# A change to a kernel

A Trainium2 kernel in raw Bass. Each change is traced through the code before it is run; then its result is given, and at the end why.

## The inputs

From the reference program:

~~~python
D_MODEL = 2048
BATCH = 1
SEQ = 256
DEPTH = 1
MIX_WIDTH = D_MODEL
POOL_WIDTH = MIX_WIDTH // 2
POOL_WINDOWS = (2, 4, 8, 16)
POOL_GROUP = POOL_WIDTH // len(POOL_WINDOWS)
ATTN_WIDTH = MIX_WIDTH - POOL_WIDTH
HEAD_DIM = 128
N_HEADS = ATTN_WIDTH // HEAD_DIM
DILATED_PATTERNS = ((128, 1), (512, 4), (2048, 16))
MAX_WINDOW = max(w for w, _ in DILATED_PATTERNS)
Q_BLOCK = 128
IN_WIDTH = POOL_WIDTH + 3 * ATTN_WIDTH
D_FF = 4 * D_MODEL
NORM_EPS = 1e-6
N_BRANCH = 4
BRANCH_WIDTH = 512
EPS = 1e-6
N_MOD = 6
DA_HEADS = 4
DA_QK_DIM = 64
DA_V_DIM = 128
N_BUCKETS = 32
MAX_DISTANCE = 128
ML_HEADS = 4
ML_DIM = 128
ML_CONV = 4
GLA_HEADS = 4
GLA_DK = 64
GLA_DV = 128
GLA_RANK = 16
GLA_TAU = 16.0
CHUNK = 64
S5_CH = 16
S5_GROUPS = BRANCH_WIDTH // S5_CH
S5_STATE = 64
FFN_HIDDEN = -(-(8 * D_MODEL) // (3 * 256)) * 256
DA_QK_W = DA_HEADS * 2 * DA_QK_DIM
DA_V_W = DA_HEADS * DA_V_DIM
ML_W = ML_HEADS * ML_DIM
GLA_K_W = GLA_HEADS * GLA_DK
GLA_V_W = GLA_HEADS * GLA_DV
def setup_inputs(seed=0):
    out = dict(first_inputs(seed))
    for name, value in second_inputs(seed + 1).items():
        if name != "x":
            out[name + "_2"] = value
    return out
def setup_inputs(seed=0):
    import zlib
    import numpy as np
    out = dict(_drawn_inputs(seed))
    spreads = {}
    factors = {'ada_b_2': 3.315,
     'norm_g_2': 7.569,
     'gla_ba_2': 6.012,
     's5_a_re_2': 64.0,
     's5_a_im_2': 64.0,
     's5_log_dt_2': 64.0,
     's5_b_re_2': 64.0,
     's5_b_im_2': 64.0,
     's5_c_re_2': 64.0,
     's5_c_im_2': 64.0,
     's5_glu_b_2': 64.0,
     'b_gate_2': 36.443,
     'rel_bias_2': 7.784}
    for name, (base, spread) in spreads.items():
        noise = np.random.default_rng([zlib.crc32(name.encode()), seed]).standard_normal(out[name].shape)
        drawn = base * np.exp(spread * noise) if base else spread * noise
        out[name] = __import__('jax').numpy.asarray(drawn.astype(out[name].dtype))
    for name, factor in factors.items():
        out[name] = (out[name] * factor).astype(out[name].dtype)
    return out
~~~

## The kernel

This version passes the check below. Parts that the changes do not touch are left out, as marked.

~~~python
from contextlib import ExitStack
import numpy as np
import concourse.bass as bass
from concourse import mybir
F32 = mybir.dt.float32
F32R = mybir.dt.float32r
ALU = mybir.AluOpType
ACT = mybir.ActivationFunctionType
AX_X = mybir.AxisListType.X
P = 128
S = 256
D = 2048
KT = D // P
TT = S // P
EPS = 1e-6
NEG = -1e30
UK = 2
COLS = 512
FT = COLS // P
RAW = 4
LEAD = 4
# ... lines 22 to 27 left out
R_IN, R_OUT, R_MLP, R_IN2, R_GATE, R_OUT2, R_FFN = 0, 8, 12, 44, 56, 76, 80
# ... lines 29 to 33 left out
POOL_WINDOWS = (2, 4, 8, 16)
POOL_PAD = max(POOL_WINDOWS)
# ... lines 36 to 38 left out
IN_ORDER = (2, 4, 6, 3, 5, 1, 0, 7)
POOL_ORDER = (2, 3, 0, 1)
SCORES_AT = (25, 28, 31, 34, 41, 44, 47, 50)
TURN_LATER = 4
BR_HEADS = 4
DA_DIM = 64
DA_SCALE = float(DA_DIM) ** -0.5
N_BUCKETS, MAX_DISTANCE = 32, 128
# ... lines 47 to 60 left out
N_SMALL = 7
# ... lines 62 to 116 left out
VEC_COLS = (len(VEC_GROUPS) - 1) * P + VEC_ROWS[-1]
# ... lines 118 to 149 left out
    cols = [w[:, in2_col(c):in2_col(c) + COLS].reshape(UA // 2, WIDE_K, P, 2, WIDE_COLS).transpose(3, 0, 2, 1, 4) for c in WIDE]
    return np.stack(cols).reshape(len(WIDE), UA, P, UK, COLS)
def shape_constants():
# ... lines 153 to 155 left out
    for qt, (at, keys) in enumerate(((0, P), (P, S))):
# ... lines 157 to 160 left out
        c["count"][:, at:at + keys] = n
        c["dist"][:, at:at + keys] = np.where(n > 0, -d, NEG)
    j, t = np.arange(P)[:, None], np.arange(P)[None, :]
    for i, level in enumerate(GLA_LEVELS):
# ... lines 165 to 171 stand in the diff
    for h in range(BR_HEADS):
        c["rowsel"][h, h * P:(h + 1) * P] = 1.0
    n = S - 1 - np.arange(384)
    exact = N_BUCKETS // 2
    large = exact + (np.log(np.maximum(n, 1) / exact) / np.log(MAX_DISTANCE / exact) * (N_BUCKETS - exact)).astype(int)
    bucket = np.where(n < exact, n, np.minimum(large, N_BUCKETS - 1))
    for i in range(384):
        if n[i] >= 0:
            c["rowsel"][64 + bucket[i], i] = 1.0
# ... lines 181 to 195 stand in the diff
    ctx = ExitStack()
    def sb(name, shape, dt=F32):
        return ctx.enter_context(nc.sbuf_tensor(name, shape, dt))
    sem = {n: ctx.enter_context(nc.semaphore(n)) for n in SEMS}
    x_in = [ctx.enter_context(nc.semaphore(f"x_in{i}")) for i in range(4)]
    raw_landed = [ctx.enter_context(nc.semaphore(f"raw_landed{i}")) for i in range(RAW)]
    ada_landed = [ctx.enter_context(nc.semaphore(f"ada_landed{i}")) for i in range(ADA_RING)]
    drained = [sem["drained0"], sem["drained1"]]
    const = sb("const", [P, CONST_COLS])
    vecs = sb("vecs", [P, VEC_COLS])
    x = sb("x", [P, KT, S])
    hop = sb("hop_part", [P, KT, 2, S], F32R)
    hop_hi, hop_lo = hop[:, :, 0], hop[:, :, 1]
    hid_hi = sb("hid_hi_part", [P, 2, FT, S], F32R)
    hid_lo = sb("hid_lo_part", [P, 2, FT, S], F32R)
    w_raw = sb("w_raw", [P, RAW, UK, COLS])
    w_hi = sb("w_hi", [P, LEAD, UK, COLS], F32R)
# ... lines 213 to 215 left out
    ones = sb("ones", [P, P])
    var, std, rstd = (sb(n, [P, S]) for n in ("var", "std", "rstd"))
    cs = sb("cs", [P, KT])
# ... lines 219 to 222 left out
    gain_rows = arena[:, 71, 0:P]
    sums = sb("token_sums", [P, 6, TT, 4])
    tok_var, tok_guess, tok_inv = (sb(n, [P, 6 * TT]) for n in ("tok_var", "tok_guess", "tok_inv"))
# ... lines 226 to 228 left out
    lam_s = sb("lam_s", [P, 8])
    bias_all = sb("bias_table", [P, BR_HEADS])
    BROWS = slice(64, 64 + N_BUCKETS + 1)
    bias_table = bias_all[BROWS, :]
# ... lines 233 to 239 left out
    s5v = sb("s5v", [P, 16, 16])
# ... lines 241 to 243 left out
    bias_scratch = nc.dram_tensor("bias_scratch", [BR_HEADS, P, 384], F32, kind="Internal")
    PS = [ctx.enter_context(nc.psum_tensor(f"ps{i}", [P, 512], F32)) for i in range(8)]
    SETS = [(PS[0], PS[1]), (PS[2], PS[3])]
    def C(name, rows=P, lo=0, n=None):
        at, w = CONST[name]
        return const[0:rows, at + lo:at + (w if n is None else lo + n)]
    def vec(name, i=0, n=1):
        g, r, k = VEC[name]
        return vecs[:, g * P + r + i:g * P + r + i + n]
    def T(t, n=None):
        return arena[:, t, :] if n is None else arena[:, t:t + n, :]
# ... lines 255 to 281 left out
    def span(t, off, n):
        return arena[:, :, :].rearrange("p a b -> p (a b)")[:, t * S + off:t * S + off + n]
# ... lines 284 to 304 left out
    w_in, w_out, w_up, w_down = (units(a[n][0]) for n in ("w_in", "w_out", "w_up", "w_down"))
# ... lines 306 to 309 left out
    NORM_TILES, NORM_DST = {1: 8, 2: 8}, {1: 0, 2: 8}
    NORM_SQ, NORM_T = {1: 16, 2: 32}, {1: 0, 2: 8}
# ... lines 312 to 315 left out
    NORM_BANK = PS[4][:, 0:S]
    block = ctx.enter_context(nc.Block())
    @block.sync
    def _(sp):
        def load_x(i):
            k0, k1 = X_PIECES[i]
            sp.dma_start(T(XT + k0, k1 - k0), x_by_dim[:, k0:k1]).then_inc(x_in[i], 16)
        def load_tokens(c):
            sp.dma_start(x_tok[:, :, part(c)],
                         a["x"][0][:, part(c)].rearrange("(t p) d -> p t d", p=P)).then_inc(sem["tokens_in"], 16)
        def load(R, j, src, cond=True):
            if cond:
                sp.wait_ge(sem["lo_ready"], R * 8 + (j - RAW + 1))
            sp.dma_start(w_raw[:, j % RAW], src).then_inc(raw_landed[j % RAW], 16)
        def load_gate_rows(g):
            sp.wait_ge(sem["gate_bias"], g + 1)
            row = a["b_gate_2"][0][g // 4:g // 4 + 1, part(g % 4)]
            for at in (0, 32):
                sp.dma_start(gate_raw[at:at + 1, :], row).then_inc(sem["gate_rows_in"], 16)
        def ada(slots, j, g, col):
            for i, u in enumerate(slots):
                if u + ADA_AHEAD == j:
                    k = i % KT
                    more = (g if isinstance(g, int) else 1) + i // KT > 0 or k >= ADA_RING
                    if more:
                        sp.wait_ge(sem["ada_used"], (g + i // KT) * KT + (k - ADA_RING + 1))
                    sp.dma_start(span(ADA_SLOTS, (k % ADA_RING) * ADA_COLS, ADA_COLS),
                                 ada_w[k, :, col(i // KT)]).then_inc(ada_landed[k % ADA_RING], 16)
# ... lines 344 to 354 stand in the diff
                    continue
                ada(ADA_FIRST, 4 * UA * g + j, G_IN, ada_cols(G_IN))
                c = IN_ORDER[4 * g + j // UA]
                load(R_IN + 4 * g, j, w_in[j % UA, :, :, c * COLS:(c + 1) * COLS])
                if g == 0 and 5 <= j < 9:
                    load_tokens(j - 5)
                if (g, j) == (0, 9):
                    sp.dma_start(const[:], consts).then_inc(sem["const_in"], 16)
# ... lines 363 to 389 left out
        def load_small(q):
            sp.wait_ge(sem["lo_ready"], in2_before(3, q))
# ... lines 392 to 402 left out
                    sp.wait_ge(sem["lo_ready"], in2_before(c, q))
# ... lines 404 to 442 left out
        for t in range(TT):
            for c in range(4):
                sp.wait_ge(sem["res_ready"], 4 + 4 * t + c + 1)
                sp.dma_start(out[0, t * P:(t + 1) * P, part(c)], LAST_TOK[:, t, part(c)]).then_inc(sem["stored"], 16)
        sp.wait_ge(sem["stored"], 16 * 8)
    @block.tensor
    def _(pe):
        def mm(o, w, r, start=True, stop=True):
            return nc.tensor.matmul(o, w, r, start=start, stop=stop, skip_group_check=True)
        def unit(R, j, s, hi, lo, k0, first, last, ftiles=FT):
            pe.wait_ge(sem["lo_ready"], R * 8 + (j + 1))
            slot = j % LEAD
            for f in range(ftiles):
                o = SETS[s][f // 2][:, (f % 2) * S:(f % 2 + 1) * S]
                cols = slice(f * P, (f + 1) * P)
                for k in range(UK):
                    mm(o, w_hi[:, slot, k, cols], hi[:, k0 + k], start=first and k == 0 and f % 2 == 0, stop=False)
                    mm(o, w_hi[:, slot, k, cols], lo[:, k0 + k], start=False, stop=False)
                    m = mm(o, w_lo[:, slot, k, cols], hi[:, k0 + k], start=False, stop=last and k == UK - 1)
            m.then_inc(sem["unit_done"], 1)
# ... lines 463 to 475 stand in the diff
                for k in range(UK):
                    m = mm(o, w_lo[:, slot, k, cols], hop_hi[:, UK * j + k], start=False, stop=last and k == UK - 1)
            m.then_inc(sem["unit_done"], 1)
        def token_unit(R, j, s, hi, lo, k0, first, last):
            pe.wait_ge(sem["lo_ready"], R * 8 + (j + 1))
# ... lines 481 to 487 left out
            m.then_inc(sem["unit_done"], 1)
        def token_half(j, s, t, hi, lo, k0, first, last, keep=0):
# ... lines 490 to 512 left out
        def wide_chunk(c, between):
            for q in range(UA):
# ... lines 515 to 517 left out
                pe.wait_ge(sem["lo_ready"], in2_done(c, q))
                wh, wl = (flat(w[:, q % LEAD]).rearrange("p (k n) -> p k n", k=WIDE_K) for w in (w_hi, w_lo))
                for f in range(2):
                    o = SETS[i % 2][f]
                    cols = slice(f * P, (f + 1) * P)
                    for k in range(WIDE_K):
                        mm(o[:], wh[:, k, cols], flat(hop[:, k0 + k]), start=k0 + k == 0, stop=False)
# ... lines 525 to 536 stand in the diff
        def turn_chunk(n, c, src, banks):
            for f in range(FT):
                for t in range(TT):
                    m = nc.tensor.transpose(PS[banks[f // 2]][:, ((f % 2) * TT + t) * P:((f % 2) * TT + t + 1) * P],
                                            src[:, t, c * COLS + f * P:c * COLS + (f + 1) * P], ident)
            m.then_inc(sem["x_turned"], 1)
        def turn_hidden(src, m, sig, count):
            pe.wait_ge(sig, count)
# ... lines 545 to 570 left out
        def pool_product(groups, banks):
            pool_w = T(32, 8)
            pe.wait_ge(sem["pool_w_in"], 16)
            for g, bank in zip(groups, banks):
                pe.wait_ge(sem["pooled"], POOL_ORDER.index(g) + 1)
# ... lines 576 to 579 left out
                m.then_inc(sem["pool_psum"], 1)
        def first_mixer(u):
            if u == 14:
# ... lines 583 to 596 stand in the diff
                        pe.wait_ge(sem["bias_copied"], 1)
                    for p in ((0, 1, 2) if h == 0 else (3, 4) if h == 4 else ()):
                        stored(p)
# ... lines 600 to 612 left out
            if u == 57:
# ... lines 614 to 617 left out
                pool_product(POOL_ORDER[0:2], (4, 5))
            if u == 59:
                pe.wait_ge(sem["mod_ready"], G_IN + 1)
# ... lines 621 to 627 stand in the diff
            early_unit(q, 0, q == UA - 1)
            first_mixer(q)
        for p in range(1, 8):
            (token_chunk if IN_ORDER[p] >= 6 else chunk)(R_IN, UA * p, H_IN + p // 2, p % 2, between=first_mixer)
        def last_heads(u):
            if u in (1, 2):
                i = u - 1
                if i == 0:
                    stored(7)
                for h in range(2):
# ... lines 638 to 645 stand in the diff
                    if c == 0:
                        pe.wait_ge(sem["a_out"], HEADS // 2 + 2)
                    else:
                        pe.wait_ge(sem["xT_ready"], TURNED[3] + c)
# ... lines 650 to 664 left out
        def last_rows(q):
            if q == 3:
                pe.wait_ge(drained[1], H_MLP + 1)
                pe.wait_ge(sem["xT_ready"], TURNED[3] + 3)
# ... lines 669 to 692 left out
                    pe.wait_ge(sem["xT_ready"], KEPT[n] + b + 1)
# ... lines 694 to 696 left out
                m.then_inc(sem["x_turned"], 1)
        def turn_rest(n, c, src):
            pe.wait_ge(sem["rows_ready"], ROW_SETS[n] + c + 1)
            pe.wait_ge(sem["xT_ready"], KEPT[n] + STAGGER + 2 * (c - 1))
# ... lines 701 to 708 left out
                        pe.wait_ge(sem["lo_ready"], R * 8 + (q + 1))
                    elif q in (1, 3):
                        turn_rest(n, 2 + q // 2, src)
                    pe.wait_ge(sem["hop_ready"], HOP[n] + STAGGER * t + q + 1)
                    m = token_half(q, 0, t, hop_hi, hop_lo, UK * q, q == 0, False, keep=HELD[n])
                    if t == 1:
                        m.then_inc(sem["unit_done"], 1)
            for q in range(STAGGER, UA):
                pe.wait_ge(sem["hop_ready"], HOP[n] + UK * (q + 1))
# ... lines 718 to 731 left out
                        pe.wait_ge(sem["lo_ready"], R * 8 + (j0 + q + 1))
# ... lines 733 to 736 left out
                        m.then_inc(sem["unit_done"], 1)
                    elif k == UB - 1:
                        m.then_inc(sem["half_done"], 1)
# ... lines 740 to 744 left out
            nc.tensor.transpose(PS[bank][:, 0:P], gains[:], ident).then_inc(sem["gain_turned"], 1)
        def gain_steps(u):
            if u == 12:
                pe.wait_ge(sem["gain_ready"], 1)
                pe.wait_ge(sem["xT_ready"], KEPT[5] + 2 * STAGGER + 4)
# ... lines 750 to 755 left out
            pe.wait_ge(sem["lo_ready"], in2_done(3, q))
# ... lines 757 to 762 left out
            m.then_inc(sem["unit_done"], 2)
# ... lines 764 to 773 left out
                        pe.wait_ge(sem["gain_rows"], 1)
# ... lines 775 to 828 left out
                    mm(PS[4][:, 0:S], C("rowsel", BR_HEADS, h * P, P), T(40)[0:BR_HEADS, :]).then_inc(sem["m_bc"], 1)
# ... lines 830 to 879 left out
                m.then_inc(sem["g_out_psum"], 1)
# ... lines 881 to 889 left out
                pe.wait_ge(sem["s_bu"], 2 * t + part)
# ... lines 891 to 894 left out
            m.then_inc(sem["s_bu_psum"], 1)
# ... lines 896 to 902 left out
            pe.wait_ge(sem["s_x"], 2 * t + part + 1)
# ... lines 904 to 979 left out
            pe.wait_ge(sem["lo_ready"], R_OUT2 * 8 + (3 * UA + q + 1))
            m = token_half(3 * UA + q, 1, 0, hop_hi, hop_lo, UK * q, False, q == UA - 1)
        m.then_inc(sem["half_done"], 1)
        for q in range(UA - STAGGER, UA):
            m = token_half(3 * UA + q, 1, 1, hop_hi, hop_lo, UK * q, False, q == UA - 1)
            m.then_inc(sem["unit_done"], 1)
# ... lines 986 to 1010 left out
                pe.wait_ge(sem["gain_ready"], 2)
# ... lines 1012 to 1021 left out
    def _(act):
        def copy(o, i, scale=1.0):
            return nc.scalar.activation(o, i, ACT.Copy, scale=scale)
        def split(R, j, first=False, cols=COLS):
            act.wait_ge(raw_landed[j % RAW], (R * (8 // RAW) + j // RAW) * 16 + 16)
            if not first:
                act.wait_ge(sem["unit_done"], R * 8 + (j - LEAD + 1))
            copy(w_hi[:, j % LEAD, :, 0:cols], w_raw[:, j % RAW, :, 0:cols]).then_inc(sem["hi_ready"], 1)
        def held_split(R, j):
            act.wait_ge(raw_landed[j % RAW], (R * (8 // RAW) + j // RAW) * 16 + 16)
            copy(held(hid_hi, j), w_raw[:, j % RAW]).then_inc(sem["hi_ready"], 1)
# ... lines 1033 to 1038 left out
        def squares(n, g, src):
            nc.scalar.activation(T(NORM_SQ[n] + 4 * g, 4), T(src + 4 * g, 4), ACT.Square).then_inc(sem["sq_ready"], 1)
# ... lines 1041 to 1045 left out
            act.wait_ge(sem["tok_var"], k)
            cols = slice(TT * i, TT * (i + n))
            inverse_root(tok_guess[:, cols], tok_var[:, cols]).then_inc(sem["tok_guess"], 1)
        def evict_turned(n, c, banks, scale, bias=None):
            act.wait_ge(sem["x_turned"], TURNED[n] + c + 1)
# ... lines 1051 to 1057 left out
            m.then_inc(sem["xT_ready"], 1)
        chained = [0]
        def then(ins):
            chained[0] += 1
            ins.then_inc(sem["act_chain"], 1)
            act.wait_ge(sem["act_chain"], chained[0])
        def inverse_root(o, v):
            return nc.scalar.activation(o, v, ACT.Abs_reciprocal_sqrt)
        def norm(n):
            guess(n)
            for k in range(NORM_TILES[n]):
                act.wait_ge(sem["normed"], NORMED[n] + k + 1)
                copy(hop_hi[:, NORM_DST[n] + k], T(NORM_T[n] + k)).then_inc(sem["hop_hi"], 1)
        def hi_pair(n, b):
            act.wait_ge(sem["xT_ready"], TURNED[n] + b // 2 + 1)
            copy(hop_hi[:, 2 * b:2 * b + 2], T(XT + 2 * b, 2)).then_inc(sem["hop_hi"], 2)
        def guess(n):
            act.wait_ge(sem["var_ready"], n)
            inverse_root(std[:], var[:]).then_inc(sem["std_ready"], 1)
        DT, MAG, THR, SIN, HALF = 0, 1, 2, 3, 4
        act.wait_ge(sem["cleared"], 1)
        copy(tok_guess[:, 0:1], ones[:, 0:1])
        act.wait_ge(sem["vec_in"], 16)
        for b in range(KT // 2):
            for i, (k0, _) in enumerate(X_PIECES):
                if k0 == 2 * b:
                    act.wait_ge(x_in[i], 16)
# ... lines 1085 to 1094 stand in the diff
                    act.wait_ge(sem["tokens_in"], 64)
                m = token_square(SUM_X, u - 7, x_tok, (0, 4, 12, 38)[u - 7])
                if u == 10:
                    m.then_inc(sem["tok_sums"], 1)
# ... lines 1099 to 1112 stand in the diff
                nc.scalar.activation(s5v[:, SIN], s5v[:, THR], ACT.Sin)
                nc.scalar.activation(s5v[:, HALF], s5v[:, THR], ACT.Sin, scale=0.5).then_inc(sem["s_sin"], 1)
            for h in range(HEADS):
# ... lines 1116 to 1122 left out
                if u == SCORES_AT[h] + TURN_LATER:
# ... lines 1124 to 1126 left out
                    copy(span(49, CW * (h % 4), CW), PS[6][:, 0:CW]).then_inc(sem["a_probsT"], 1)
                if h < HEADS // 2 and u == SCORES_AT[h] + TURN_LATER + 1:
                    act.wait_ge(sem["a_out_psum"], h + 1)
                    copy(T(8 + h), PS[7][:, 0:S]).then_inc(sem["a_out"], 1)
            for i, first in enumerate((0, 2)):
                if u == (57, 59)[i]:
                    for g, bank in zip(POOL_ORDER[first:first + 2], ((4, 5), (6, 7))[i]):
                        act.wait_ge(sem["pool_psum"], POOL_ORDER.index(g) + 1)
                        for f in range(2):
# ... lines 1136 to 1145 stand in the diff
            if j == 61:
                norm(1)
        for j in range(4 * UA):
# ... lines 1149 to 1152 left out
            if j in (1, 2):
                act.wait_ge(sem["a_out_psum"], HEADS // 2 + j)
                copy(T(10 + 2 * j, 2), halves(PS[(7, 5)[j - 1]][:])).then_inc(sem["a_out"], 1)
# ... lines 1156 to 1167 left out
            if 0 <= b < 6:
                act.wait_ge(sem["unit_done"], R_OUT * 8 + 3 * UA + b + 1)
                hi_pair(3, b)
        def hidden_relu(s, H, m):
# ... lines 1172 to 1177 left out
            nc.scalar.activation(T(0, FT), T(0, FT), ACT.Square).then_inc(sem["hid_sq"], 1)
# ... lines 1179 to 1187 left out
                token_square(SUM_MLP, 3, x_tok, 40).then_inc(sem["tok_sums"], 1)
# ... lines 1189 to 1207 left out
            act.wait_ge(sem["s_spilled"], 16 * S5_TILES)
# ... lines 1209 to 1220 left out
            act.wait_ge(sem["tok_var"], k)
            cols = slice(TT * SUM_MID + t, TT * SUM_Y + t + 1, TT)
            inverse_root(tok_guess[:, cols], tok_var[:, cols]).then_inc(sem["tok_guess"], 1)
        def hi_half(n, t, b):
            cols = slice(t * P, (t + 1) * P)
            act.wait_ge(sem["xT_ready"], KEPT[n] + STAGGER * t + b + 1)
            copy(hop_hi[:, 2 * b:2 * b + 2, cols], T(XT + 2 * b, 2)[:, :, cols]).then_inc(sem["hop_hi"], 1)
        def act_rest_pair(n, c, gain, shift):
            act.wait_ge(sem["x_turned"], TURNED[n] + 2 * STAGGER + c - 1)
            act.wait_ge(sem["xT_ready"], KEPT[n] + 2 * STAGGER + 2 * (c - 2))
# ... lines 1231 to 1234 left out
            m.then_inc(sem["xT_ready"], 1)
        def hi_rest(n, b):
            act.wait_ge(sem["xT_ready"], KEPT[n] + 2 * STAGGER + b - 4 + 1)
            copy(hop_hi[:, 2 * b:2 * b + 2], T(XT + 2 * b, 2)).then_inc(sem["hop_hi"], 2)
# ... lines 1239 to 1246 left out
        def act_turned_half(n, t, b, gain, shift):
            act.wait_ge(sem["x_turned"], TURNED[n] + STAGGER * t + b + 1)
            act.wait_ge(sem["xT_ready"], KEPT[n] + STAGGER * t + b)
            for k in range(2 * b, 2 * b + 2):
                m = nc.scalar.activation(T(XT + k)[:, t * P:(t + 1) * P], PS[4 + b][:, (k % 2) * P:(k % 2 + 1) * P], ACT.Identity,
                                         scale=gain[:, k:k + 1], bias=mod[:, shift * KT + k:shift * KT + k + 1])
            m.then_inc(sem["xT_ready"], 1)
# ... lines 1254 to 1259 left out
        half_square(3, 0, 8).then_inc(sem["tok_sums"], 1)
# ... lines 1261 to 1269 left out
        half_square(3, 1, 28).then_inc(sem["tok_sums"], 1)
# ... lines 1271 to 1282 left out
            act.wait_ge(sem["unit_done"], in2_before(*ahead))
            if ahead[0] == 3:
                copy(small(w_hi, slot), small(w_raw, slot)).then_inc(sem["hi_ready"], 2)
            else:
                copy(w_hi[:, slot], w_raw[:, slot]).then_inc(sem["hi_ready"], 1)
# ... lines 1288 to 1291 left out
            act.wait_ge(sem["unit_done"], in2_done(c, q))
# ... lines 1293 to 1305 left out
                    act.wait_ge(sem["gain_turned"], 1)
                    copy(gain_rows[32:32 + KT, :], PS[4][32:32 + KT, 0:P]).then_inc(sem["gain_rows"], 1)
# ... lines 1308 to 1397 left out
                nc.scalar.activation(T(36, 4), T(36, 4), ACT.Silu).then_inc(sem["g_sig"], 1)
# ... lines 1399 to 1405 left out
                act.wait_ge(sem["g_out_psum"], 1)
                for b in range(2):
                    m = copy(T(2 * b, 2), halves(PS[6 + b][:]), scale=GLA_SCALE)
                m.then_inc(sem["g_out"], 1)
                act.wait_ge(sem["g_out"], 1)
# ... lines 1411 to 1416 left out
            act.wait_ge(sem["s_bu_psum"], 2 * t + part + 1)
            if t:
                if part:
                    act.wait_ge(sem["s_x"], 2 * t)
                else:
                    act.wait_ge(sem["s_first"], t)
            for b in range(2):
                m = copy(BU[part][:, 2 * b:2 * b + 2], halves(PS[4 + b][:]))
            m.then_inc(sem["s_bu"], 1)
# ... lines 1426 to 1478 left out
                    act.wait_ge(sem["unit_done"], (R_GATE + 15) * 8 + 30 + b + 1)
# ... lines 1480 to 1486 left out
            act.wait_ge(sem["tok_var"], k)
            inverse_root(tok_guess[:, col:col + n], tok_var[:, col:col + n]).then_inc(sem["tok_guess"], 1)
# ... lines 1489 to 1498 left out
                m.then_inc(sem["mix_read"], 1)
# ... lines 1500 to 1502 left out
        act.wait_ge(sem["half_done"], 3)
        mix_square(3, 0, span(67, 0, COLS)).then_inc(sem["mix_read"], 1)
# ... lines 1505 to 1509 left out
                             accum_out=sums[:, SUM_X, 0, 1:2]).then_inc(sem["tok_sums"], 1)
        row_guess(6, NEXT_COL[0])
        act.wait_ge(sem["unit_done"], R_FFN * 8)
        mix_square(3, 1, span(69, 0, COLS)).then_inc(sem["mix_read"], 1)
# ... lines 1514 to 1580 left out
    def _(dve):
        V = nc.vector
        steps = [0]
        def then(ins):
            steps[0] += 1
            ins.then_inc(sem["dve_chain"], 1)
            dve.wait_ge(sem["dve_chain"], steps[0])
# ... lines 1588 to 1616 left out
        def norm(n, src, gain, midway=None):
            dve.wait_ge(sem["sum_ready"], n)
            V.tensor_scalar(var[:], NORM_BANK, 1.0 / (NORM_TILES[n] * P), EPS, ALU.mult, ALU.add).then_inc(sem["var_ready"], 1)
            dve.wait_ge(sem["std_ready"], n)
            then(newton(rstd[:], var[:], std[:]))
            tiles, dst, lag = NORM_TILES[n], NORM_DST[n], 1
            for i in range(tiles + lag):
                if midway is not None and i == 4:
                    midway()
                if i < tiles:
                    stt(T(NORM_T[n] + i), src(i), gain(i), rstd[:], ALU.mult, ALU.mult).then_inc(sem["normed"], 1)
                k = i - lag
                if k >= 0:
                    dve.wait_ge(sem["hop_hi"], HOP[n] + k + 1)
                    V.tensor_tensor(hop_lo[:, dst + k], T(NORM_T[n] + k), hop_hi[:, dst + k].bitcast(F32),
                                    ALU.subtract).then_inc(sem["hop_ready"], 1)
        def lo_pair(n, b):
            dve.wait_ge(sem["hop_hi"], HOP[n] + 2 * (b + 1))
            V.tensor_tensor(hop_lo[:, 2 * b:2 * b + 2], T(XT + 2 * b, 2), hop_hi[:, 2 * b:2 * b + 2].bitcast(F32),
                            ALU.subtract).then_inc(sem["hop_ready"], 2)
# ... lines 1637 to 1644 left out
        dve.sem_inc(drained[0], 1)
        dve.sem_inc(drained[1], 1)
        dve.sem_inc(sem["cleared"], 1)
        def by_token(ap, tiles):
            return ap.unsqueeze(1).to_broadcast([P, tiles, S])
        for b in range(KT // 2):
            dve.wait_ge(sem["hop_hi"], 2 * (b + 1))
            for k in range(2 * b, 2 * b + 2):
                m = stt(hop_lo[:, k], T(XT + k), vec("norm_mix_g", k), hop_hi[:, k].bitcast(F32), ALU.mult, ALU.subtract)
# ... lines 1654 to 1669 stand in the diff
        def ada(slots, j, g):
            for i, u in enumerate(slots):
                if u == j:
# ... lines 1673 to 1694 left out
        def first_mixer(u):
            for h in range(HEADS):
                s, stat = span(46, CW * (h % 2), CW), st[:, h % 2]
                if u == SCORES_AT[h]:
# ... lines 1699 to 1702 left out
                    stt(s, C("dist"), slope / A_SCALE, PS[4][:, 0:CW], ALU.mult, ALU.add).then_inc(sem["a_masked"], 1)
# ... lines 1704 to 1718 left out
        def scaled_chunk(p):
            dve.wait_ge(sem["unit_done"], R_IN * 8 + UA * (p + 1))
            if IN_ORDER[p] >= 6:
                for t in range(TT):
                    m = V.tensor_scalar(T(4 * IN_ORDER[p], 4)[:, :, t * P:(t + 1) * P],
                                        SETS[p % 2][t][:].rearrange("p (h d) -> p h d", h=4), inverse(SUM_X, t), None, ALU.mult)
                m.then_inc(drained[p % 2], 1)
                return
            for b in range(2):
                m = V.tensor_tensor(T(4 * IN_ORDER[p] + 2 * b, 2), halves(SETS[p % 2][b][:]), by_token(inv0, 2), ALU.mult)
            m.then_inc(drained[p % 2], 1)
        DT, MAG, THR, SIN, HALF, COS, RE, IM, DEN, FRE, FIM, T0, T1, K = range(14)
        are, aim = vec("s5_a_re_2", 0, 16), vec("s5_a_im_2", 0, 16)
# ... lines 1732 to 1738 stand in the diff
            then(V.tensor_scalar(v(K), v(K), -ROUND, None, ALU.add))
            for part in TWO_PI:
                then(stt(v(THR), v(K), -part, v(THR), ALU.mult, ALU.add))
            V.tensor_scalar(v(THR), v(THR), -PI_BELOW, PI_BELOW, ALU.max, ALU.min).then_inc(sem["s_trig"], 1)
        def s5_discrete():
            dve.wait_ge(sem["s_sin"], 1)
# ... lines 1745 to 1769 left out
        def s5_powers(levels):
            for l in levels:
# ... lines 1772 to 1779 left out
                then(V.tensor_tensor(c1, c1, v(T0), ALU.subtract))
                then(stt(s1, c0, 2.0, s0, ALU.mult, ALU.mult))
        coefficients = {18: s5_angle, 24: s5_discrete, 35: s5_factor, 37: s5_outputs,
                        38: lambda: s5_powers(range(3)), 39: lambda: s5_powers(range(3, 6)),
# ... lines 1784 to 1789 stand in the diff
            if j == 40:
                dve.sem_inc(sem["s_pow"], 1)
            if j == 11:
                token_variance(1, SUM_X, sem["tok_sums"], 1)
            if j == 12:
                token_inverse(1, SUM_X)
                dve.wait_ge(sem["const_in"], 16)
                for t in range(TT):
                    m = V.tensor_scalar(span(46, t * P, P), ident, inverse(SUM_X, t), None, ALU.mult)
# ... lines 1799 to 1810 stand in the diff
                scaled_chunk(j // UA)
            ada(ADA_FIRST, j, G_IN)
# ... lines 1813 to 2422 left out
        dve.wait_ge(sem["tok_sums"], 7)
        row_variance(cols[0], SUM_FFN, 0, 4).then_inc(sem["tok_var"], 1)
# ... lines 2425 to 2430 left out
        dve.wait_ge(sem["tok_sums"], 8)
        row_variance(cols[1], SUM_FFN, 1, 4).then_inc(sem["tok_var"], 1)
# ... lines 2433 to 2437 left out
    def _(pool):
        G = nc.gpsimd
        steps = [0]
        def then(ins):
            steps[0] += 1
            ins.then_inc(sem["pool_chain"], 1)
            pool.wait_ge(sem["pool_chain"], steps[0])
        def small(o, i):
            pool.dma_start(o, i).then_inc(sem["small_in"], 16)
        pool.wait_ge(sem["cleared"], 1)
        pool.wait_ge(sem["lo_ready"], 12)
# ... lines 2449 to 2454 left out
        for o in s5c:
            small(flat(o[:]), s5_in[:, at:at + 256])
# ... lines 2457 to 2469 stand in the diff
            w = POOL_WINDOWS[g]
            p = IN_ORDER.index(g // 2)
# ... lines 2472 to 2477 left out
            while lag < w:
                src, dst = bufs[cur], bufs[1 - cur]
                then(G.tensor_tensor(dst[:, :, pad:], src[:, :, pad:], src[:, :, pad - lag:pad + S - lag], ALU.add))
# ... lines 2481 to 2494 stand in the diff
            n = 1 << l
            c1, s1 = (s5pow[i][:, l, 4 * t:4 * t + 4].unsqueeze(2).to_broadcast([P, 4, n]) for i in range(2))
# ... lines 2497 to 2505 left out
        pool.wait_ge(sem["hop_ready"], HOP[5])
        pool.wait_ge(sem["s_pow"], 1)
        for t in range(S5_TILES):
            pool.wait_ge(sem["hid_ready"], 3 * t + 1)
            if t:
                pool.wait_ge(sem["s_spilled"], 16 * t)
# ... lines 2512 to 2522 left out
            pool.dma_start(s5_scratch[t], flat(T(16, 12))).then_inc(sem["s_spilled"], 16)
        pool.wait_ge(sem["hop_ready"], HOP[7])
# ... lines 2525 to 2528 left out
        pool.dma_start(bias[:, :, 0:P], bass.AP(tensor, P - 1 + P, at + [[1, P]])).then_inc(sem["bias_in"], 16)
        pool.dma_start(bias[:, :, P:CW], bass.AP(tensor, P - 1, at + [[1, S]])).then_inc(sem["bias_in"], 16)
# ... lines 2531 to 2609 left out
~~~

## The check

Each version is built for the chip and then run in the instruction-level simulator with its race detector on. The run must end, and the outputs must be finite and agree with the reference within bounds. A version can fail by a data race, a semaphore race, a deadlock, NaN or inf, wrong values, a read of memory that it has not written, or a refusal by the build. The simulator fills memory that was never written with NaN and refuses most reads of bytes that still belong to an earlier tile.

## Change 1, to the kernel above

~~~diff
--- before.py
+++ after.py
@@ -165,7 +165,7 @@
         c["levels"][:, i * P:(i + 1) * P] = ((t // level) % 2 == 1) & (j // level == t // level - 1)
     c["causal"][:] = np.where(j >= t, 0.0, NEG)
     for g, w in enumerate(POOL_WINDOWS):
-        c["poolfix"][:, g * POOL_PAD:(g + 1) * POOL_PAD] = 1.0 / np.minimum(np.arange(POOL_PAD) + 1, w)
+        c["poolfix"][:, g * POOL_PAD:(g + 1) * POOL_PAD] = w / np.minimum(np.arange(POOL_PAD) + 1, w)
     for ii in range(4):
         for g in range(8):
             c["s5c"][:, ii * 8 + g] = (g == 2 * ii + np.arange(P) // S5_STATE)
@@ -181,15 +181,15 @@
         else:
             c["rowsel"][64 + N_BUCKETS, i] = NEG
     return np.concatenate([c[n] for n in CONST], axis=1)
-SEMS = """const_in gain_turned gain_ready vec_in tokens_in small_in x_turned cs_ready lam_sums lam_exps
-bias_rows_ready bias_psum bias_copied bias_in hi_ready lo_ready unit_done drained0 drained1 sq_ready sum_ready
-var_ready std_ready normed hop_hi hop_ready tok_sums tok_var tok_guess half_done inv_psum xT_ready gain_rows wide_in mix_read
+SEMS = """first_in first_hi const_in gain_turned gain_ready vec_in tokens_in small_in x_turned cs_ready lam_sums exps_ready
+bias_copied bias_in hi_ready lo_ready unit_done drained0 drained1 sq_ready sq_summed sum_ready
+var_ready std_ready normed hop_hi hop_ready tok_sums tok_var tok_guess half_done early_psum xT_ready gain_rows wide_in mix_read
 pool_w_in pooled pool_psum pool_ready a_scores a_masked a_negmax a_exp a_probs a_probsT_psum a_probsT
 a_out_psum a_out hid_sq hid_turned hid_hi hid_ready ada_used mod_psum mod_summed mod_ready gates_ready d_scores
 d_masked d_negmax d_exp d_probs d_probsT_psum d_probsT d_out_psum d_out branch_ready hn_sq hn_sum
 hn_var hn_std m_conv m_silu m_absz m_log m_rows m_bc m_BT m_qk m_A m_E m_S m_ST_psum m_ST m_out_psum
 m_out m_sig g_z_psum g_z g_absz g_log g_arg g_exp g_qk g_att_psum g_att_read g_att g_x_copied
-g_out_psum g_out g_sig s_dt s_trig s_sin s_pow s_spilled s_in0 s_in1 s_c0 s_c1 s_bu_psum s_bu s_first s_x
+g_out_psum g_out g_sig s_trig s_sin s_pow s_spilled s_in0 s_in1 s_c0 s_c1 s_bu_psum s_bu s_first s_x
 s_y_psum s_y s_z s_glu_psum s_glu glu_in x_normed x_parked x_back op_hi sig_free merged_hi merged_ready res_ready stored
 wide_lo gate_rows_in gate_bias_hi gate_bias merged_turned merged_kept half_added half_gained act_chain dve_chain pool_chain scratch_out rows_ready inverse_ready cleared""".split()
 def two_blocks(nc, a, consts, columns, x_by_dim, s5_in, s5_blocks, small_in, wide_in2, out):
@@ -344,11 +344,16 @@
         def ada_cols(g):
             return lambda i: slice((g + i) * ADA_COLS, (g + i + 1) * ADA_COLS)
         load_x(0)
-        sp.dma_start(vecs[:], columns).then_inc(sem["vec_in"], 16)
-        for q in range(RAW):
-            load(0, q, w_in[q, :, :, IN_ORDER[0] * COLS:(IN_ORDER[0] + 1) * COLS], cond=False)
+        sp.dma_start(vecs[:, 0:KT], columns[:, 0:KT]).then_inc(sem["vec_in"], 16)
+        first = slice(IN_ORDER[0] * COLS, (IN_ORDER[0] + 1) * COLS)
+        sp.dma_start(w_raw[:, 0, 0], w_in[0, :, 0, first]).then_inc(sem["first_in"], 16)
+        sp.dma_start(w_raw[:, 0, 1], w_in[0, :, 1, first]).then_inc(raw_landed[0], 16)
+        load_x(1)
+        for q in range(1, RAW):
+            load(0, q, w_in[q, :, :, first], cond=False)
             if q < 3:
                 load_x(q + 1)
+        sp.dma_start(vecs[:, KT:], columns[:, KT:]).then_inc(sem["vec_in"], 16)
         for g in range(2):
             for j in range(4 * UA):
                 if g == 0 and j < RAW:
@@ -463,13 +468,18 @@
         def early_unit(j, s, last):
             def place(f):
                 return SETS[s][f // 2][:, (f % 2) * S:(f % 2 + 1) * S], slice(f * P, (f + 1) * P)
-            pe.wait_ge(sem["hi_ready"], R_IN * 8 + (j + 1))
             slot = j % LEAD
-            for f in range(FT):
-                o, cols = place(f)
-                for k in range(UK):
+            def high(k):
+                for f in range(FT):
+                    o, cols = place(f)
                     mm(o, w_hi[:, slot, k, cols], hop_hi[:, UK * j + k], start=j == 0 and k == 0 and f % 2 == 0, stop=False)
                     mm(o, w_hi[:, slot, k, cols], hop_lo[:, UK * j + k], start=False, stop=False)
+            if j == 0:
+                pe.wait_ge(sem["first_hi"], 1)
+                high(0)
+            pe.wait_ge(sem["hi_ready"], R_IN * 8 + (j + 1))
+            for k in range(1 if j == 0 else 0, UK):
+                high(k)
             pe.wait_ge(sem["lo_ready"], R_IN * 8 + (j + 1))
             for f in range(FT):
                 o, cols = place(f)
@@ -525,12 +535,10 @@
                         m = mm(o[:, 0:S], wl[:, k, cols], hop_hi[:, k0 + k], start=False, stop=k0 + k == KT - 1)
                 m.then_inc(sem["unit_done"], 1)
                 between(UA * c + q)
-        def norm_sum(n, groups):
-            sq = T(NORM_SQ[n], NORM_TILES[n])
-            for g in groups:
-                pe.wait_ge(sem["sq_ready"], 2 * (n - 1) + g + 1)
-                for k in range(4 * g, 4 * g + 4):
-                    m = mm(NORM_BANK, ones[:], sq[:, k], start=k == 0, stop=k == NORM_TILES[n] - 1)
+        def norm_sum(n):
+            pe.wait_ge(sem["sq_summed"], n)
+            for k in range(2):
+                m = mm(NORM_BANK, ones[:], T(NORM_SQ[n] + k), start=k == 0, stop=k == 1)
             m.then_inc(sem["sum_ready"], 1)
         def normed(n):
             return lambda q: pe.wait_ge(sem["hop_ready"], (HOP[1] if n == 2 else HOP[n]) + UK * (q + 1))
@@ -583,14 +591,12 @@
                 pe.wait_ge(sem["inverse_ready"], 1)
                 for t in range(TT):
                     m = mm(PS[4][:, t * P:(t + 1) * P], ones[:], span(46, t * P, P))
-                m.then_inc(sem["inv_psum"], 1)
+                m.then_inc(sem["early_psum"], 1)
             if u == 17:
                 pe.wait_ge(drained[0], H_IN + 2)
                 pe.wait_ge(sem["const_in"], 16)
-                pe.wait_ge(sem["bias_rows_ready"], 1)
-                for h in range(BR_HEADS):
-                    m = mm(PS[4 + h][:, 0:384], span(50, h * P, P)[BROWS, :], C("rowsel", n=384)[BROWS, :])
-                m.then_inc(sem["bias_psum"], 1)
+                pe.wait_ge(sem["small_in"], 16 * N_SMALL)
+                mm(PS[4][0:BR_HEADS, 0:384], bias_table, C("rowsel", n=384)[BROWS, :]).then_inc(sem["early_psum"], 1)
             for h in range(HEADS):
                 if u == SCORES_AT[h]:
                     if h == 0:
@@ -621,7 +627,7 @@
                 pool_product(POOL_ORDER[2:4], (6, 7))
             if u == 61:
                 pe.wait_ge(sem["pool_ready"], 4)
-                norm_sum(1, range(2))
+                norm_sum(1)
         pe.wait_ge(drained[0], H_IN + 1)
         for q in range(UA):
             normed(0)(q)
@@ -638,8 +644,8 @@
                     g = 2 * i + h
                     m = weighted_values(PS[(7, 5)[i]][:, h * S:(h + 1) * S], T(28 + g), span(49, CW * g, CW))
                 m.then_inc(sem["a_out_psum"], 1)
-            if u == 3:
-                norm_sum(2, range(2))
+            if u == 4:
+                norm_sum(2)
             for c in range(3):
                 if u == OUT_LAST[c] + 2:
                     pe.wait_ge(drained[c % 2], H_OUT + c // 2 + 2)
@@ -1085,10 +1091,17 @@
             for k in range(2 * b, 2 * b + 2):
                 m = copy(hop_hi[:, k], T(XT + k), scale=vec("norm_mix_g", k))
             m.then_inc(sem["hop_hi"], 2)
-            if b < LEAD:
+            if b == 0:
+                act.wait_ge(sem["first_in"], 16)
+                copy(w_hi[:, 0, 0], w_raw[:, 0, 0]).then_inc(sem["first_hi"], 1)
+                act.wait_ge(raw_landed[0], 16)
+                act.wait_ge(sem["first_hi"], 1)
+                copy(w_hi[:, 0, 1], w_raw[:, 0, 1]).then_inc(sem["hi_ready"], 1)
+            elif b < LEAD:
                 split(0, b, first=True)
         def first_mixer(u):
             if u == 4:
+                act.wait_ge(sem["vec_in"], 32)
                 nc.scalar.activation(cs[:], vec("c_2", 0, KT), ACT.Silu).then_inc(sem["cs_ready"], 1)
             if 7 <= u < 11:
                 if u == 7:
@@ -1099,14 +1112,12 @@
             if u == 12:
                 token_guess(1, SUM_X)
             if u == 17:
-                act.wait_ge(sem["bias_psum"], 1)
-                for h in range(BR_HEADS):
-                    m = copy(span(32, h * 384, 384), PS[4 + h][:, 0:384])
-                m.then_inc(sem["bias_copied"], 1)
+                act.wait_ge(sem["early_psum"], 2)
+                copy(span(32, 0, 384)[0:BR_HEADS, :], PS[4][0:BR_HEADS, 0:384]).then_inc(sem["bias_copied"], 1)
             if u == 15:
                 act.wait_ge(sem["lam_sums"], 1)
-                nc.scalar.activation(lam_s[:, 2:4], lam_s[:, 0:2], ACT.Exp).then_inc(sem["lam_exps"], 1)
-                nc.scalar.activation(s5v[:, DT], s5v[:, 15], ACT.Exp).then_inc(sem["s_dt"], 1)
+                nc.scalar.activation(lam_s[:, 2:4], lam_s[:, 0:2], ACT.Exp)
+                nc.scalar.activation(s5v[:, DT], s5v[:, 15], ACT.Exp).then_inc(sem["exps_ready"], 1)
             if u == 21:
                 act.wait_ge(sem["s_trig"], 1)
                 nc.scalar.activation(s5v[:, MAG], s5v[:, MAG], ACT.Exp)
@@ -1136,10 +1147,12 @@
                             m = nc.scalar.activation(T(2 * g + f), PS[bank][:, f * S:(f + 1) * S], ACT.Copy,
                                                      scale=vec("pool_scale", 2 * g + f))
                         m.then_inc(sem["pool_ready"], 1)
+            if u == 58:
+                act.wait_ge(sem["pool_ready"], 2)
+                squares(1, 1, 0)
             if u == 60:
                 act.wait_ge(sem["pool_ready"], 4)
-                for g in range(2):
-                    squares(1, g, 0)
+                squares(1, 0, 0)
         for j in range(8 * UA):
             split(R_IN, j + LEAD)
             first_mixer(j)
@@ -1654,16 +1667,12 @@
             m.then_inc(sem["hop_ready"], 2)
             if b < LEAD:
                 split(0, b)
-        def bias_rows():
+        def lambda_sums():
             dve.wait_ge(sem["small_in"], 16 * N_SMALL)
-            for h in range(BR_HEADS):
-                m = V.tensor_scalar(span(50, h * P, P)[BROWS, :], ones[BROWS, :],
-                                    bias_table[:, h:h + 1], None, ALU.mult)
-            m.then_inc(sem["bias_rows_ready"], 1)
             then(V.tensor_tensor(lam_prod, lam[:, 0::2, :], lam[:, 1::2, :], ALU.mult))
             V.reduce_sum(lam_s[:, 0:2], lam_prod, axis=AX_X).then_inc(sem["lam_sums"], 1)
         def negative_lambda():
-            dve.wait_ge(sem["lam_exps"], 1)
+            dve.wait_ge(sem["exps_ready"], 1)
             then(V.tensor_tensor(lam_s[:, 4:5], lam_s[:, 3:4], lam_s[:, 2:3], ALU.subtract))
             then(V.tensor_scalar(lam_s[:, 5:6], lam_s[:, 4:5], -LAM_INIT, None, ALU.add))
         neg_lam = lam_s[:, 5:6]
@@ -1732,7 +1741,7 @@
         def v(i):
             return s5v[:, i]
         def s5_angle():
-            dve.wait_ge(sem["s_dt"], 1)
+            dve.wait_ge(sem["exps_ready"], 1)
             then(V.tensor_tensor(v(MAG), v(DT), are, ALU.mult))
             then(V.tensor_tensor(v(THR), v(DT), aim, ALU.mult))
             then(V.tensor_scalar(v(K), v(THR), float(1 / (2 * np.pi)), ROUND, ALU.mult, ALU.add))
@@ -1784,6 +1793,10 @@
                         40: lambda: s5_powers(range(6, 8))}
         inv0 = T(45)
         for j in range(8 * UA):
+            if j == 14:
+                dve.wait_ge(sem["early_psum"], 1)
+                then(V.tensor_copy(inv0, PS[4][:, 0:S]))
+                scaled_chunk(0)
             split(R_IN, j + LEAD)
             if j in coefficients:
                 coefficients[j]()
@@ -1799,12 +1812,8 @@
                 m.then_inc(sem["inverse_ready"], 1)
             if j == 8:
                 dve.wait_ge(sem["cs_ready"], 1)
-            if j == 14:
-                dve.wait_ge(sem["inv_psum"], 1)
-                then(V.tensor_copy(inv0, PS[4][:, 0:S]))
-                scaled_chunk(0)
             if j == 15:
-                bias_rows()
+                lambda_sums()
             if j == 17:
                 negative_lambda()
             if j % UA == UA - 1 and 0 < j // UA < 7:
@@ -2457,13 +2466,12 @@
             at += 256
         small(s5v[:, 15, :], s5_in[:, at:at + 16])
         pool.wait_ge(sem["bias_copied"], 1)
-        pool.dma_start(bias_scratch[:].rearrange("h p j -> p h j"),
-                       span(32, 0, BR_HEADS * 384).rearrange("p (h j) -> p h j", h=BR_HEADS)).then_inc(sem["scratch_out"], 16)
+        pool.dma_start(bias_scratch[:], span(32, 0, 384)[0:BR_HEADS, :].unsqueeze(1).to_broadcast([BR_HEADS, P, 384])
+                       ).then_inc(sem["scratch_out"], 16)
         pool.wait_ge(sem["scratch_out"], 16)
         pool.dma_start(T(32, 8), a["pool_w"][0].rearrange("g (c p) f -> p (g c) f", p=P)).then_inc(sem["pool_w_in"], 16)
         pad = POOL_PAD
         bufs = [span(40, 2 * (pad + S) * i, 2 * (pad + S)).rearrange("p (a b) -> p a b", a=2) for i in range(2)]
-        head = span(55, 0, 2 * pad).rearrange("p (a b) -> p a b", a=2)
         for b in bufs:
             then(G.memset(b, 0.0))
         for g in POOL_ORDER:
@@ -2481,14 +2489,25 @@
                 cur, lag = 1 - cur, 2 * lag
             tail = bufs[cur]
             scale = C("poolfix", lo=g * pad, n=pad).unsqueeze(1).to_broadcast([P, 2, pad])
-            then(G.tensor_tensor(head, tail[:, :, pad:2 * pad], scale, ALU.mult))
-            then(G.tensor_tensor(head, head, u[:, :, 0:pad], ALU.subtract))
+            then(G.tensor_tensor(tail[:, :, pad:2 * pad], tail[:, :, pad:2 * pad], scale, ALU.mult))
             then(G.tensor_scalar(tail[:, :, pad:], tail[:, :, pad:], 1.0 / w, None, ALU.mult))
-            then(G.tensor_tensor(u, tail[:, :, pad:], u, ALU.subtract))
-            then(G.tensor_copy(u[:, :, 0:pad], head))
-            pool.sem_inc(sem["pooled"], 1)
+            G.tensor_tensor(u, tail[:, :, pad:], u, ALU.subtract).then_inc(sem["pooled"], 1)
+            pool.wait_ge(sem["pooled"], POOL_ORDER.index(g) + 1)
+        def square_pair(n, count, g):
+            pool.wait_ge(sem["sq_ready"], count)
+            o, i = T(NORM_SQ[n] + 4 * g, 2), T(NORM_SQ[n] + 4 * g + 2, 2)
+            then(G.tensor_tensor(o, o, i, ALU.add))
+        def square_sum(n):
+            o, i = T(NORM_SQ[n], 2), T(NORM_SQ[n] + 4, 2)
+            G.tensor_tensor(o, o, i, ALU.add).then_inc(sem["sq_summed"], 1)
+        square_pair(1, 1, 1)
+        square_pair(1, 2, 0)
+        square_sum(1)
+        square_pair(2, 3, 0)
         pool.wait_ge(sem["a_out_psum"], HEADS // 2 + 2)
         pool.dma_start(wide, a["norm_final_g"].partition_broadcast(P)).then_inc(sem["wide_in"], 16)
+        square_pair(2, 4, 1)
+        square_sum(2)
         mask = C("s5c").rearrange("p (i g) -> p i g", i=4).unsqueeze(3).to_broadcast([P, 4, 8, S5_CH])
         cosT, sinT = T(16, 4), T(20, 4)
         def table_level(t, l):
~~~

### Trace

1. Hunks in order.
- poolfix becomes `w / min(...)`.
- SEMS: first_in, first_hi, exps_ready, sq_summed, early_psum arrive; lam_exps, s_dt, inv_psum, bias_psum, bias_rows_ready leave.
- SP: vecs arrives as two DMAs on vec_in; the first weight unit as two DMAs on first_in and raw_landed[0].
- PE: early_unit split by k; norm_sum takes two pre-summed tiles; bias product becomes one matmul into PS[4][0:4, 0:384]; second norm_sum moves from u 3 to u 4.
- ACT: first split in halves, vec_in 32 at u 4, one bias copy, exps_ready, squares at u 58 and 60.
- DVE: bias_rows becomes lambda_sums; the j 14 block moves ahead of split.
- Pool: broadcast scratch store, in-place pool head, square additions.

2. SP loads of x. Is any piece loaded twice? After load_x(0) comes `load_x(1)`; q=1 gives load_x(2), q=2 gives load_x(3), q=3 none. Each piece goes once, on its own x_in[i].

3. First weight unit. `w_raw[:, 0, 0]` signals first_in and `w_raw[:, 0, 1]` raw_landed[0]. ACT waits first_in 16, copies half 0, waits raw_landed[0] 16 and first_hi 1, copies half 1, and raises hi_ready to 1. One DMA feeds each of those semaphores at that value. The next writer of slot 0 is j=4, behind `sem["lo_ready"]` at 1, which follows DVE's split. DVE's wait lines in split are left out, but a wait on hi_ready 1 would order both halves. Counts per slot stay 16 per load, so the later raw_landed thresholds hold.

4. early_unit, j=0. high(0) runs f=0 with start in bank 0, f=1 without, f=2 with start in bank 1, f=3 without. high(1) accumulates. The PSUM page says start clears the whole bank's bits; f=1 follows f=0 in its bank and finds clear bits, so it overwrites. For j=3, `range(0, UK)` runs both k with start False. The sums are unchanged.

5. vec_in. SP issues `vecs[:, 0:KT]` with +16, then, after loads that carry cond=False, `vecs[:, KT:]` with +16. Does anything make SP hold the second until ACT has passed its first wait? Between them stand load_x and `load(0, q, ..., cond=False)`; load waits only `if cond:`, and load_x has no wait. So both DMAs are in flight on vec_in. ACT's first wait is unchanged, `act.wait_ge(sem["vec_in"], 16)`, followed by `scale=vec("norm_mix_g", k)`.
The DMA page of the Trainium skill states that up to 16 engines each contribute their own increment, that completion is not FIFO per issuing engine, and that two in-flight DMAs sharing one semaphore can satisfy the first threshold with the second's increments. Thus 9 from the first plus 7 from the second meet 16 while part of columns 0:KT has not landed. If the second DMA uses k<16 engines its remainder is even posted at once. The wait of 32 at u 4 needs every increment and is sound; the wait of 16 is not. The other split loads use separate semaphores (x_in[i], raw_landed[i], first_in), and tokens_in is waited on only at its total, 64. This is a semaphore race on vec_in, open.

6. Columns. norm_mix_g must lie in 0:KT; the VEC table is left out. cs, pool_scale and the s5 vectors are read after the 32 wait, directly or through exps_ready.

7. early_psum. PE increments at u 14 and u 17. DVE waits 1, ACT waits 2; both increments come from PE in program order. PS[4] is rewritten at u 17 after `drained[0], H_IN + 2`, which scaled_chunk(0) raises after inv0 was copied and chained. The H_IN value is left out. Scores at u 25 wait bias_copied.

8. DVE j=14 before split(18). By then splits to index 17 are done, lo_ready 18. PE's step at u 14 needs lo_ready 15 and inverse_ready from j 12. No cycle arises.

9. Bias product. lhsT is bias_table, rows 64..96 by 4; rhs is rowsel on the same rows, so M=4 and N=384 in one bank, fp32. This gives h by i, as the former four products did on each partition. Row 96 needs the ones that the old rows also used; its writer is left out. PE now waits small_in itself at the full 16*N_SMALL, which every small DMA must meet. The store broadcasts a source with step 0, which the DMA page permits; dim 0 is the four partitions.

10. exps_ready. Both Exp run on ACT's FIFO, with the increment on the second. negative_lambda and s5_angle wait 1. No wait on a removed name remains in the printed lines.

11. Pool head. Columns pad..2pad become sum*w/min, then all are multiplied by 1/w, then u is subtracted: sum/min - u, as before. Each step is chained, and the last waits on pooled at index+1.

12. Squares. Groups 2 and 3 write T(4..7), pool_ready 2; ACT squares them to T(20..23), sq_ready 1. Then T(0..3) goes to T(16..19), sq_ready 2. Pool folds 22,23 into 20,21, then 18,19 into 16,17, then 20,21 into 16,17; PE sums two tiles. K tiles 16..23 were last read by scores up to u 50, before pool_product at 57 whose result ACT awaited. For norm 2 the same fold runs on T(32..39); ACT's squares and the unit order around u 4 are left out, so neither its deadlock risk nor a bank clash can be settled.

13. Weighing. Arithmetic and new waits close where printed. The one open fault is step 5: a wait of 16 on vec_in with two unordered DMAs able to meet it, present at the very start of the kernel. The detector is expected to report it before the possible stale read of vecs matters. The forecast is a semaphore race.

Verdict before the run: it fails with a semaphore race (chance of passing: 14 in 100).

### Result

The version failed with a semaphore race.

~~~text
SemaphoreRace: SP (I-62) increments semaphore 105:vec_in from 16 to 32 and is not ordered after Activation (I-11455)'s wait for it >= 16, which can be met by SP (I-53) (incremented it to 16) and also by this update: on hardware the wait may pass after either.
~~~

## Trying a fix

Step 5 found it: I-53 is the `vecs[:, 0:KT]` load, I-62 the `vecs[:, KT:]` load, and Activation's I-11455 is the wait for `vec_in` at 16. The repair must order I-62's increments after I-53's; an SP wait does so without another semaphore.

~~~diff
--- before.py
+++ after.py
@@ -354,4 +354,5 @@
             if q < 3:
                 load_x(q + 1)
+        sp.wait_ge(sem["vec_in"], 16)
         sp.dma_start(vecs[:, KT:], columns[:, KT:]).then_inc(sem["vec_in"], 16)
         for g in range(2):
~~~

SP now issues the second load only after all 16 increments of the first, so Activation's wait for 16 can count nothing else, and its wait for 32 still needs both. SP waits only on its own load, so no deadlock follows. No semaphore or memory is added. What remains is a second fault in left-out lines: an early reader of columns past KT, or the order of the squares for the second norm around u 4. Chance of passing: 82 in 100.

The patched version passed the check.

The pass confirms that `vec_in` no longer races and that no second fault stops the check; the patched version was not run on a chip. The patch cures the fault. It gives up the overlap of the two `vecs` loads, and SP's later loads also queue behind the wait. The forecast's "must" was too strict: the second load could also be ordered after ACT's wait for 16, or raise a semaphore of its own. Such a semaphore, waited on by ACT at `u == 4`, would keep those loads free; it was not run. The forecast's worry about left-out lines was a guess that this run did not bear out.

## Why change 1 failed

The deciding rule comes from the Trainium skill's DMA page: engines post their increments separately, so two in-flight DMAs on one semaphore can meet the first threshold before the first has landed. An increment that the wait did not count is safe when it is ordered after the wait or after the increments that the wait counted; here I-62 was ordered after neither. Before the change `vecs` came in one DMA, so 16 meant all of it.

A chip could be harmed: `scale=vec("norm_mix_g", k)` could read columns not yet landed. How often is not run.

The trace in hindsight. Step 5 decided it and holds: it looked for a wait on SP between the two loads, found none, and the patched version supplies exactly that wait.

Steps 3, 6, 7, 9 and 12 leaned partly on left-out lines: DVE's split, the VEC table, the H_IN value, row 96 of the bias table, and the units around u 4. The patched version keeps those parts, and its pass in the simulator answers those doubts there; it settles nothing about the chip. The trace named no second fault, and the run showed none.

To carry over. When one load is split into two DMAs on the same semaphore, check every existing wait on it: a wait below the total of all increments that can be in flight before it passes no longer shows that the first part has landed. Ordering the second DMA after the first has landed, or after the wait, restores that meaning.
